# A change to a kernel

A Trainium2 kernel in raw Bass. Each change is traced through the code before it is run; then its result is given, and at the end why.

## The inputs

From the reference program:

~~~python
D_MODEL = 1024
BATCH = 1
SEQ = 256
DEPTH = 1
GRID_W = 64
CTX_LEN = 256
N_MIXERS = 2
MIXER_GDN = 0
MIXER_POOL = 1
N_DIRS = 2
GDN_HEADS = 8
GDN_HEAD_DIM = 128
GDN_KEY_DIM = GDN_HEADS * GDN_HEAD_DIM
GDN_VALUE_DIM = GDN_HEADS * GDN_HEAD_DIM
GDN_QKV_DIM = 2 * GDN_KEY_DIM + GDN_VALUE_DIM
GDN_AB_DIM = N_DIRS * 2 * GDN_HEADS
GDN_PROJ_DIM = GDN_QKV_DIM + GDN_VALUE_DIM + GDN_AB_DIM
CONV_W = 5
CHUNK = 64
POOL_WINDOWS = (2, 4, 8, 16)
POOL_GROUPS = len(POOL_WINDOWS)
POOL_GROUP_DIM = D_MODEL // POOL_GROUPS
N_EXPERTS = 16
EC_CAPACITY_FACTOR = 2
D_EXPERT = 2048
N_MOD = 6
RMS_EPS = 1e-6
DEPTH_2 = 2
Q_BLOCK = 128
D_RNN = 1024
N_RNN_BLOCKS = 8
RNN_BLOCK = D_RNN // N_RNN_BLOCKS
CONV_WIDTH = 4
LRU_C = 8.0
N_HEADS = 16
HEAD_DIM = 64
D_ATTN = N_HEADS * HEAD_DIM
D_FF = 2816
EPS = 1e-6
N_BRANCH = 2
OFF_LRU_X = 0
OFF_LRU_G = OFF_LRU_X + D_RNN
OFF_Q = OFF_LRU_G + D_RNN
OFF_K = OFF_Q + D_ATTN
OFF_V = OFF_K + D_ATTN
OFF_F = OFF_V + D_ATTN
def setup_inputs(seed=0):
    out = dict(first_inputs(seed))
    for name, value in second_inputs(seed + 1).items():
        if name != "x":
            out[name + "_2"] = value
    return out
def setup_inputs(seed=0):
    import zlib
    import numpy as np
    out = dict(_drawn_inputs(seed))
    spreads = {}
    factors = {'ctx': 4.091,
     'c_ctx': 8.0,
     'b_mod': 2.801,
     'norm_mix_g': 8.0,
     'norm_ffn_g': 8.0,
     'gdn_o_gain': 8.0,
     'g_ffn1_2': 4.462,
     'g_mix_2': 4.825,
     'b_gate_2': 8.0,
     'conv_b_2': 2.822,
     'b_a_2': 26.841,
     'b_x_2': 8.0,
     'g_q_2': 8.0,
     'g_k_2': 8.0,
     'g_ffn2_2': 5.088}
    for name, (base, spread) in spreads.items():
        noise = np.random.default_rng([zlib.crc32(name.encode()), seed]).standard_normal(out[name].shape)
        drawn = base * np.exp(spread * noise) if base else spread * noise
        out[name] = __import__('jax').numpy.asarray(drawn.astype(out[name].dtype))
    for name, factor in factors.items():
        out[name] = (out[name] * factor).astype(out[name].dtype)
    return out
~~~

## The kernel

This version passes the check below. Parts that the changes do not touch are left out, as marked.

~~~python
from contextlib import ExitStack
import concourse.bass as bass
from concourse import mybir
ALU = mybir.AluOpType
ACT = mybir.ActivationFunctionType
F32 = mybir.dt.float32
AX_X = mybir.AxisListType.X
P = 128
D = 1024
KC = D // P
T = 256
NT = T // P
# ... lines 13 to 26 left out
AH = 16
HD = 64
# ... lines 29 to 35 left out
C_CAUSAL = 7
# ... lines 37 to 46 left out
        self.sem = {n: ctx.enter_context(nc.semaphore(f"{stage}_{n}")) for n in per_turn}
        self.made = {n: 0 for n in per_turn}
    def next(self, name):
        self.made[name] += 1
        return self.sem[name]
    def value(self, turn, name, count):
        return turn * self.per[name] + count
# ... lines 54 to 65 left out
        def sb(name, shape):
            return ctx.enter_context(nc.sbuf_tensor(name, shape, F32))
        const = env.const
        ident = const[:, C_ID, :]
        ones = const[:, C_ONES, :]
        ring = env.ring
        ps = env.ps
# ... lines 73 to 79 left out
        uT = sb("uT", [P, KC, 2 * T])
# ... lines 81 to 87 left out
        gates = sb("gates", [P, 4, 16])
# ... lines 89 to 117 left out
        S = sb("state", [P, 2, P])
# ... lines 119 to 121 left out
        oT = sb("oT", [P, HEADS, T])
# ... lines 123 to 214 left out
            pe.wait_ge(pre.sem["xn"], 4)
# ... lines 216 to 229 left out
            pe.wait_ge(pre.sem["gates"], 1)
# ... lines 231 to 314 left out
                            pe.wait_ge(hs.sem["S"], hs.value(h, "S", 2 * (c - 1) + d + 1))
# ... lines 316 to 403 left out
                act.wait_ge(hs.sem["v_ps"], hs.value(h, "v_ps", 1))
# ... lines 405 to 426 left out
                act.wait_ge(hs.sem["o_ps"], hs.value(h, "o_ps", 1))
# ... lines 428 to 447 left out
                nc.vector.tensor_scalar(xrow[:, t, :], xrow[:, t, :], stat[:, 0, t:t + 1], None, ALU.mult).then_inc(pre.next("xn"), 1)
# ... lines 449 to 473 left out
            nc.vector.scalar_tensor_tensor(gates[:], gt1[:, 2], -1.0, alog[:].unsqueeze(1).to_broadcast((P, 4, 16)), ALU.mult, ALU.mult).then_inc(pre.next("gates"), 1)
# ... lines 475 to 489 left out
                def link(ins):
                    ins.then_inc(hs.next("dself"), 1)
                    dve.wait_ge(hs.sem["dself"], hs.value(h, "dself", hs.made["dself"]))
# ... lines 493 to 570 left out
                            nc.vector.tensor_copy(S[:, d, :], ps[2 + d][:, 0:P]).then_inc(hs.next("S"), 1)
                        else:
                            nc.vector.scalar_tensor_tensor(S[:, d, :], S[:, d, :], hsc[:, 4, u:u + 1], ps[2 + d][:, 0:P], ALU.mult, ALU.add).then_inc(hs.next("S"), 1)
# ... lines 574 to 604 left out
def first_block_moe(nc, env):
    a = env.inputs
    with ExitStack() as ctx:
        def sb(name, shape):
            return ctx.enter_context(nc.sbuf_tensor(name, shape, F32))
        const, ring, ps, hT, modT, vec = env.const, env.ring, env.ps, env.hT, env.modT, env.vec
        ident = const[:, C_ID, :]
        ones = const[:, C_ONES, :]
        S = EXPERTS * CAP
        G = 4
        GC = D // G
        uT = sb("moe_uT", [P, KC, T])
# ... lines 617 to 621 left out
        mx = sb("aff_stats", [P, 3, NT])
# ... lines 623 to 631 left out
        hid = sb("hidden", [P, 512])
# ... lines 633 to 732 left out
        def _(act):
# ... lines 734 to 738 left out
            for t in range(NT):
                nc.scalar.activation(aff[:, t, :], ps[1][:, t * EXPERTS:(t + 1) * EXPERTS], ACT.Exp, bias=mx[:, 0, t:t + 1],
                                              accum_out=mx[:, 1, t:t + 1]).then_inc(pre.next("m_exp"), 1)
# ... lines 742 to 757 left out
        def _(dve):
            def link(ins):
                ins.then_inc(pre.next("m_self"), 1)
                dve.wait_ge(pre.sem["m_self"], pre.made["m_self"])
# ... lines 762 to 776 left out
            for e in range(EXPERTS):
                if e % 2 == 0:
                    dve.wait_ge(pre.sem["rank_rows_ps"], e // 2 + 1)
                row = ps[(e // 2) % 8][:, (e % 2) * T:(e % 2 + 1) * T]
# ... lines 781 to 832 left out
def layer_plan():
# ... lines 834 to 836 left out
    for name, out, parts in (("w_down1_2", down1, (3, 3, 3, 3, 3, 3, 2, 2)), ("w_down2_2", down2, (4, 3, 3, 3, 3, 3, 3))):
        k = 0
        for n in parts:
# ... lines 840 to 850 stand in the diff
    assert len(plan) % NR == 0
    return plan
# ... lines 853 to 855 left out
V_FFN, V_MIX, V_BG, V_CW, V_CB, V_BA, V_BX, V_LAM, V_GQ, V_GK, V_BF, NVL = (0, 96), 8, 16, 32, 64, 72, 80, 88, 104, 105, 106, 107
# ... lines 857 to 867 left out
def second_block(nc, env, out):
    a = env.inputs
    with ExitStack() as ctx:
        def sb(name, shape):
            return ctx.enter_context(nc.sbuf_tensor(name, shape, F32))
        const, ring, ps, hT = env.const, env.ring, env.ps, env.hT
        ident = const[:, C_ID, :]
# ... lines 875 to 877 left out
        vl = sb("layer_vecs", [P, NVL])
        lam = sb("lru_softplus", [P, 5, KC])
# ... lines 880 to 886 stand in the diff
        xr = sb("lru_x", [P, KC, T])
        sqn = xr
        r = sb("lru_r", [P, KC, T])
        ig = sb("lru_i", [P, KC, T])
        la = xr
        gl = sb("lru_gelu", [P, KC, T])
        oT = uT
        sqb = sb("qk_squares", [P, 512])
        rnb = sb("rnorms", [P, 512])
# ... lines 896 to 914 stand in the diff
        def full_at(layer, i):
            return layer * (16 * LAYER_SLABS // NR) + 16 * (EXPERTS * EXPERT_SLABS // NR + (i % NR < EARLY_MOD) + i // NR + 1)
# ... lines 917 to 953 left out
        def _(pe):
# ... lines 955 to 958 left out
            with pe.Fori(0, LAYERS) as l:
                pe.wait_ge(ly.sem["layer_done"], ly.value(l, "layer_done", 1))
                slab = [0]
                def take():
                    i = slab[0]
                    pe.wait_ge(env.full[i % NR], full_at(l, i))
                    return ring[:, i % NR, :]
                def used(ins):
                    ins.then_inc(env.slab_free, 1)
                    slab[0] += 1
# ... lines 969 to 971 left out
                            pe.wait_ge(ly.sem["nsq"], ly.value(l, "nsq", 4 * n + k // 2 + 1))
                        i = nc.tensor.matmul(ps[0][:, 0:T], ones, sqn[:, k, :], start=(k == 0), stop=(k == KC - 1))
                    i.then_inc(ly.next("nsum_ps"), 1)
                    pe.wait_ge(ly.sem["xn"], ly.value(l, "xn", 8 * n + 8))
                def columns(x, bank_of, name, before):
                    w = take()
                    for b in range(2):
                        before(b)
                        bank = ps[bank_of(b)]
                        for j in (2 * b, 2 * b + 1):
                            for k in range(KC):
                                i = nc.tensor.matmul(bank[:, (j % 2) * T:(j % 2 + 1) * T], w[:, k * 512 + j * P:k * 512 + (j + 1) * P], x[:, k, :],
                                                     start=(j % 2 == 0 and k == 0), stop=(k == KC - 1), skip_group_check=True)
                        if b == 0:
                            i.then_inc(ly.next(name), 1)
                    return i
                def ffn(n):
                    banks = 2 * FC // 2
                    for s in range(banks // 2):
                        def before(b, s=s):
                            at = 2 * s + b - 4
                            if at >= 0:
                                if at < FC // 2:
                                    pe.wait_ge(ly.sem["gate_act"], ly.value(l, "gate_act", 11 * n + at + 1))
                                else:
                                    pe.wait_ge(ly.sem["hid"], ly.value(l, "hid", 11 * n + at - 11 + 1))
# ... lines 998 to 1002 left out
                        pe.wait_ge(ly.sem["hid"], ly.value(l, "hid", 11 * n + (k0 + nk - 1) // 2 + 1))
# ... lines 1004 to 1017 left out
                for s in range(4):
                    w = take()
                    for b in (2 * s, 2 * s + 1):
                        if b >= 4:
                            pe.wait_ge(ly.sem["qk_norm"], ly.value(l, "qk_norm", b - 3))
                        for j in range(2):
                            jj = 2 * (b % 2) + j
                            for k in range(KC):
                                i = nc.tensor.matmul(ps[b % 4][:, j * T:(j + 1) * T], w[:, k * 512 + jj * P:k * 512 + (jj + 1) * P], uT[:, k, :],
                                                     start=(j == 0 and k == 0), stop=(k == KC - 1), skip_group_check=True)
                        if b % 2 == 0:
                            i.then_inc(ly.next("qk_ps"), 1)
                        else:
# ... lines 1031 to 1036 stand in the diff
                        if s == 0 and t == 1:
                            qk_sums(7)
                        pe.wait_ge(ly.sem["qk_norm"], ly.value(l, "qk_norm", 5 + 2 * s + t))
                        for k in range(KC):
                            i = nc.tensor.matmul(ps[2 * s + t][:, :], uT[:, k, t * P:(t + 1) * P], w[:, k * 512:(k + 1) * 512], start=(k == 0), stop=(k == KC - 1))
# ... lines 1042 to 1122 stand in the diff
                    used(columns(xr, lambda b, s=s: 2 * s + b, "wo_ps", lambda b: None))
                norm(2)
                ffn(1)
                assert slab[0] == LAYER_SLABS
            pe.wait_ge(ly.sem["layer_done"], ly.value(LAYERS, "layer_done", 1))
            for t in range(NT):
                for k in range(KC):
                    i = nc.tensor.transpose(ps[2 * t + k // 4][:, (k % 4) * P:(k % 4 + 1) * P], hT[:, k, t * P:(t + 1) * P], ident)
                    if k % 4 == 3:
# ... lines 1132 to 1138 stand in the diff
            return env.slab_free, l * LAYER_SLABS + SLABS_BEFORE + first_slab + b // 2 + 1
        def through(l, i):
            return l * LAYER_SLABS + SLABS_BEFORE + i + 1
        def two(ap):
            return ap.rearrange("p (k t) -> p k t", k=2)
        @block.scalar
        def _(act):
            with act.Fori(0, LAYERS) as l:
                act.wait_ge(ly.sem["layer_done"], ly.value(l, "layer_done", 1))
                act.wait_ge(ly.sem["vl"], ly.value(l, "vl", 1))
# ... lines 1149 to 1153 left out
                    act.wait_ge(ly.sem["nsum_ps"], ly.value(l, "nsum_ps", n + 1))
# ... lines 1155 to 1159 left out
                act.wait_ge(ly.sem["l_self"], ly.value(l, "l_self", 3))
# ... lines 1161 to 1164 left out
                for b in range(8):
                    act.wait_ge(*bank_of_run(l, "qk_ps", b, S_QK))
# ... lines 1167 to 1169 left out
                    if b >= 1:
                        if b >= 2:
                            act.wait_ge(ly.sem["qk_norm"], ly.value(l, "qk_norm", b - 1))
                        nc.scalar.activation(rnb[:], ps[4 + (b - 1) % 2][:, :], ACT.Sqrt, bias=env.eps[:, 0:1], scale=1.0 / HD).then_inc(ly.next("qk_root"), 1)
# ... lines 1174 to 1232 stand in the diff
        def _(dve):
            dve.wait_ge(pre.sem["lvecs_ps"], 1)
            nc.vector.tensor_copy(vall[:], ps[0][:, 0:LAYERS * P].rearrange("p (l n) -> p l n", l=LAYERS)[:, :, 0:NVL]).then_inc(pre.next("lvecs"), 1)
            dve.wait_ge(pre.sem["lvecs"], 1)
            nc.vector.memset(mx[:, 0, 0, 0:1], 0.0).then_inc(ly.sem["layer_done"], 1)
            with dve.Fori(0, LAYERS) as l:
                dve.wait_ge(ly.sem["layer_done"], ly.value(l, "layer_done", 1))
                def link(ins):
                    ins.then_inc(ly.next("l_self"), 1)
                    dve.wait_ge(ly.sem["l_self"], ly.value(l, "l_self", ly.made["l_self"]))
                nc.vector.tensor_copy(vl[:], vall[:, bass.ds(l, 1), :].rearrange("p o n -> p (o n)")).then_inc(ly.next("vl"), 1)
                dve.wait_ge(ly.sem["vl"], ly.value(l, "vl", 1))
# ... lines 1245 to 1260 left out
                nc.vector.tensor_scalar(lam[:, 4, :], lam[:, 2, :], LRU_C / 2, None, ALU.mult).then_inc(ly.next("lam"), 1)
                def norm(n):
                    c0 = (V_FFN[0], V_MIX, V_FFN[1])[n]
                    dve.wait_ge(ly.sem["nroot"], ly.value(l, "nroot", n + 1))
                    link(nc.vector.reciprocal(rnb[:, 0:T], rnb[:, 0:T]))
                    for k in range(KC):
                        nc.vector.scalar_tensor_tensor(uT[:, k, :], hT[:, k, :], vl[:, c0 + k:c0 + k + 1], rnb[:, 0:T], ALU.mult, ALU.mult).then_inc(ly.next("xn"), 1)
                def ffn(n):
# ... lines 1269 to 1273 left out
                        nc.vector.tensor_tensor(hid[:, c:c + 2, :], two(ps[b % 4][:, :]), hid[:, c:c + 2, :], ALU.mult).then_inc(ly.next("hid"), 1)
                    dve.wait_ge(env.slab_free, through(l, S_DOWN_END[n]))
                    for c in range(4):
                        ins = nc.vector.scalar_tensor_tensor(hT[:, 2 * c:2 * c + 2, :], two(ps[4 + c][:, :]), 0.5, hT[:, 2 * c:2 * c + 2, :], ALU.mult, ALU.add)
# ... lines 1278 to 1283 left out
                for b in range(8):
                    dve.wait_ge(ly.sem["qk_root"], ly.value(l, "qk_root", b + 1))
                    link(nc.vector.reciprocal(rnb[:], rnb[:]))
# ... lines 1287 to 1318 stand in the diff
                    link(nc.vector.tensor_tensor(ig[:, sl, :], ig[:, sl, :], r[:, sl, :], ALU.mult))
                    for n in (2 * c, 2 * c + 1):
# ... lines 1321 to 1344 stand in the diff
                for b in range(4):
                    dve.wait_ge(*bank_of_run(l, "ya_ps", b, S_AO))
                    link(nc.vector.tensor_tensor(gates[:, 8 + 2 * b:10 + 2 * b, :], gates[:, 8 + 2 * b:10 + 2 * b, :], two(ps[4 + b][:, :]), ALU.mult))
                    nc.vector.tensor_tensor(xr[:, 2 * b:2 * b + 2, :], gates[:, 2 * b:2 * b + 2, :], gates[:, 8 + 2 * b:10 + 2 * b, :], ALU.add).then_inc(ly.next("m"), 1)
                for b in range(4):
                    dve.wait_ge(*bank_of_run(l, "wo_ps", b, S_WO))
                    nc.vector.tensor_tensor(hT[:, 2 * b:2 * b + 2, :], two(ps[b][:, :]), hT[:, 2 * b:2 * b + 2, :], ALU.add).then_inc(ly.next("res"), 1)
                norm(2)
                ffn(1).then_inc(ly.next("layer_done"), 1)
# ... lines 1354 to 1359 left out
def build(nc, inputs, out, stages="abc", dbg=None):
    env = Env()
    env.inputs = inputs
    with ExitStack() as ctx:
        env.ctx = ctx
        def sb(name, shape):
            return ctx.enter_context(nc.sbuf_tensor(name, shape, F32))
        env.const = sb("const_masks", [P, N_SHARED, P])
        env.ring = sb("slab_ring", [P, NR, SLAB])
        env.hT = sb("hT", [P, KC, T])
        env.modT = sb("modT", [P, 2, 48])
        env.vec = sb("vec_cols", [P, 216])
        env.eps = sb("eps_col", [P, 1])
        env.ps = [ctx.enter_context(nc.psum_tensor(f"bank{i}", [P, 512], F32)) for i in range(8)]
        env.full = [ctx.enter_context(nc.semaphore(f"slot_full{i}")) for i in range(NR)]
        env.slab_free = env.ctx.enter_context(nc.semaphore("slab_free"))
        env.stage_done = env.ctx.enter_context(nc.semaphore("stage_done"))
# ... lines 1377 to 1379 left out
        env.load = load
# ... lines 1381 to 1384 left out
        env.layer_prefetch = (lambda sp: layer_prefetch(nc, env, sp)) if "c" in stages else (lambda sp: None)
# ... lines 1386 to 1430 left out
def kernel(**inputs):
# ... lines 1432 to 1437 left out
    for name in _INS:
        arrays[f"in_{name}"] = _np.ascontiguousarray(inputs[name])
        aps[name] = nc.dram_tensor(f"in_{name}", arrays[f"in_{name}"].shape, _mybir.dt.float32, kind="ExternalInput").ap()
    arrays["in_masks"] = constants()
    aps["const"] = nc.dram_tensor("in_masks", arrays["in_masks"].shape, _mybir.dt.float32, kind="ExternalInput").ap()
# ... lines 1443 to 1446 left out
~~~

## The check

Each version is built for the chip and then run in the instruction-level simulator with its race detector on. The run must end, and the outputs must be finite and agree with the reference within bounds. A version can fail by a data race, a semaphore race, a deadlock, NaN or inf, wrong values, a read of memory that it has not written, or a refusal by the build. The simulator fills memory that was never written with NaN and refuses most reads of bytes that still belong to an earlier tile.

## Change 1, to the kernel above

~~~diff
--- before.py
+++ after.py
@@ -840,11 +840,13 @@
             out.append((name, "rows", k, n))
             k += n
         assert k == FC
-    w = [("w_in_2", "cols", 2 * D + n * 512, 512) for n in range(6)]
+    w = [("w_in_2", "cols", 2 * D + n * 512, 512) for n in range(4)]
     w += [("w_in_2", "cols", 5 * D, AH)]
+    w += [("w_in_2", "cols", 4 * D + n * 512, 512) for n in range(2)]
     w += [("w_in_2", "cols", n * 512, 512) for n in range(2)]
+    w += [("w_in_2", "cols", D, 512)]
     w += [("w_a_2", "blocks", 0, 8), ("w_x_2", "blocks", 0, 8)]
-    w += [("w_in_2", "cols", D + n * 512, 512) for n in range(2)]
+    w += [("w_in_2", "cols", D + 512, 512)]
     w += [("w_in_2", "cols", 5 * D + AH + n * 512, 512) for n in range(4)]
     w += [(name, "cols", n * 512, 512) for name in ("w_lru_out_2", "w_attn_out_2", "w_o_2") for n in range(2)]
     plan = up1 + down1 + w + up2 + down2
@@ -880,7 +882,7 @@
         uT = sb("layer_uT", [P, KC, T])
         hid = sb("ffn_hidden", [P, FC, T])
         gates = hid[:, 0:16, :]
-        Sx = hid[:, 16:22, :].rearrange("p a b -> p (a b)").rearrange("p (h c) -> p h c", h=4)
+        Sx = hid[:, 16:22, :].rearrange("p a b -> p (a b)").rearrange("p (b h c) -> p b h c", b=2, h=2)
         qn = sb("qnT", [P, KC, T])
         kn = sb("knT", [P, KC, T])
         vtok = sb("v_tokens", [P, NT, D])
@@ -896,19 +898,19 @@
         pT = sb("probsT", [P, 384])
         fg = sb("forget", [AH, 3, T])
         cumt = sb("cum_tokens", [P, NT, AH])
-        mx = sb("attn_stats", [P, 3, NT, 4])
+        mx = sb("attn_stats", [P, 2, 3, NT, 2])
         xrow = r[:].rearrange("p k t -> p (k t)")
         s_rows = ctx.enter_context(nc.semaphore("layer_rows_loaded"))
         s_out = ctx.enter_context(nc.semaphore("out_stored"))
         pre = Signals(nc, ctx, "out", {"rows_zero": 0, "lvecs_ps": 0, "lvecs": 0, "outT_ps": 0, "out_rows": 0})
         ly = Signals(nc, ctx, "layer", {
-            "layer_done": 1, "vl": 1, "l_self": 69, "nsq": 12, "nsum_ps": 3, "nroot": 3, "xn": 24,
+            "layer_done": 1, "vl": 1, "l_self": 77, "nsq": 12, "nsum_ps": 3, "nroot": 3, "xn": 24,
             "up_ps": 22, "gate_act": 22, "hid": 22, "res": 8,
             "qk_ps": 4, "qk_sq": 8, "qk_sum_ps": 8, "qk_root": 8, "qk_norm": 8, "v_ps": 2, "v_out": 4,
             "f_in": 1, "f_act": 3, "cum": 1, "cumT_ps": 1, "cumt": 1,
             "lx_ps": 2, "xr0": 4, "xr": 4, "ra_ps": 3, "r": 4, "ix_ps": 3, "i": 4, "lg_ps": 2, "lgelu": 4, "g_ps": 4, "gate": 8,
             "lam_y": 1, "lam": 1, "ix": 4, "lexp": 1, "ltanh": 1, "lsqrt": 1, "lru": 4,
-            "s_ps": 16, "s_masked": 4, "s_max": 4, "s_exp": 4, "p_norm": 4, "pT_ps": 16, "pT": 16, "o_ps": 4, "o_out": 4,
+            "s_ps": 8, "s_masked": 8, "s_max": 8, "s_exp": 8, "p_norm": 8, "pT_ps": 16, "pT": 16, "o_ps": 8, "o_out": 8,
             "yl_ps": 2, "ml": 4, "ya_ps": 2, "m": 4, "wo_ps": 2})
         stage = ctx.enter_context(ExitStack())
         block = stage.enter_context(nc.Block())
@@ -1031,6 +1033,10 @@
                             used(i)
                         if b >= 1:
                             qk_sums(b - 1)
+                w = take()
+                for k in range(KC):
+                    i = nc.tensor.matmul(ps[6][0:AH, 0:T], w[:, k * AH:(k + 1) * AH], uT[:, k, :], start=(k == 0), stop=(k == KC - 1))
+                used(i)
                 for s in range(2):
                     w = take()
                     for t in range(NT):
@@ -1042,81 +1048,100 @@
                         if t == 0:
                             i.then_inc(ly.next("v_ps"), 1)
                     used(i)
-                w = take()
+                def scores(p):
+                    if p:
+                        pe.wait_ge(ly.sem["s_masked"], ly.value(l, "s_masked", p))
+                    for lo, hi, q0 in ((0, P, 0), (P, 384, P)):
+                        for hh in range(2):
+                            r0 = hh * HD
+                            nc.tensor.matmul(ps[4 + hh][:, lo:hi], qn[r0:r0 + HD, p, q0:q0 + P], kn[r0:r0 + HD, p, 0:hi - lo],
+                                             start=(lo == 0), stop=False, skip_group_check=True)
+                    for lo, hi in ((0, P), (P, 384)):
+                        for hh in range(2):
+                            row = ident[0:AH, 2 * p + hh:2 * p + hh + 1].to_broadcast((AH, P))
+                            i = nc.tensor.matmul(ps[4 + hh][:, lo:hi], row, fg[:, 2, 0:hi - lo], start=False, stop=True, skip_group_check=True)
+                    i.then_inc(ly.next("s_ps"), 1)
+                def probs_transposed(p, hh):
+                    if hh == 0:
+                        pe.wait_ge(ly.sem["p_norm"], ly.value(l, "p_norm", p + 1))
+                    pe.wait_ge(ly.sem["pT"], ly.value(l, "pT", 2 * p + hh)) if p + hh else pe.wait_ge(ly.sem["cumt"], ly.value(l, "cumt", 1))
+                    for n in range(3):
+                        i = nc.tensor.transpose(ps[6][:, n * P:(n + 1) * P], Sx[:, p % 2, hh, n * P:(n + 1) * P], ident)
+                    i.then_inc(ly.next("pT_ps"), 1)
+                def head_out(p, hh):
+                    pe.wait_ge(ly.sem["pT"], ly.value(l, "pT", 2 * p + hh + 1))
+                    if hh == 0 and p >= 2:
+                        pe.wait_ge(ly.sem["o_out"], ly.value(l, "o_out", p - 1))
+                    h, r0 = 2 * p + hh, hh * HD
+                    ob = ps[7][r0:r0 + HD, (p % 2) * T:(p % 2 + 1) * T]
+                    nc.tensor.matmul(ob, vtok[:, 0, h * HD:(h + 1) * HD], pT[:, 0:T], start=True, stop=False, skip_group_check=True)
+                    i = nc.tensor.matmul(ob[:, P:], vtok[:, 1, h * HD:(h + 1) * HD], pT[:, T:384], start=False, stop=True, skip_group_check=True)
+                    if hh == 1:
+                        i.then_inc(ly.next("o_ps"), 1)
+                def with_pair(step, x, name, banks, before):
+                    w = take()
+                    if step < 8:
+                        scores(step)
+                    for j in range(4):
+                        if j % 2 == 0:
+                            before(j // 2)
+                        if step and j == 1:
+                            probs_transposed(step - 1, 0)
+                        elif step and j == 2:
+                            head_out(step - 1, 0)
+                            probs_transposed(step - 1, 1)
+                        elif step and j == 3:
+                            head_out(step - 1, 1)
+                        for k in range(KC):
+                            i = nc.tensor.matmul(ps[banks[j // 2]][:, (j % 2) * T:(j % 2 + 1) * T], w[:, k * 512 + j * P:k * 512 + (j + 1) * P], x[:, k, :],
+                                                 start=(j % 2 == 0 and k == 0), stop=(k == KC - 1), skip_group_check=True)
+                        if j == 1:
+                            i.then_inc(ly.next(name), 1)
+                    used(i)
+                def wait_v(s):
+                    return lambda b: pe.wait_ge(ly.sem["v_out"], ly.value(l, "v_out", 2 * s + b + 1))
+                def wait_n(name, n):
+                    return lambda b: pe.wait_ge(ly.sem[name], ly.value(l, name, n + b + 1))
+                pe.wait_ge(ly.sem["cum"], ly.value(l, "cum", 1))
                 pe.wait_ge(ly.sem["qk_norm"], ly.value(l, "qk_norm", 8))
-                for k in range(KC):
-                    i = nc.tensor.matmul(ps[4][0:AH, 0:T], w[:, k * AH:(k + 1) * AH], uT[:, k, :], start=(k == 0), stop=(k == KC - 1))
-                used(i)
-                def lx_before(b, s=0):
-                    pe.wait_ge(ly.sem["f_in"], ly.value(l, "f_in", 1)) if s == 1 else None
-                used(columns(uT, lambda b: 6 + b, "lx_ps", lambda b: None))
-                used(columns(uT, lambda b: 4 + b, "lx_ps", lambda b: lx_before(b, 1)))
+                for t in range(NT):
+                    i = nc.tensor.matmul(ps[6][:, t * AH:(t + 1) * AH], fg[:, 1, t * P:(t + 1) * P], ident[0:AH, 0:AH], start=(t == 0), stop=True,
+                                         skip_group_check=True)
+                i.then_inc(ly.next("cumT_ps"), 1)
+                with_pair(0, uT, "lx_ps", (0, 1), wait_v(0))
+                with_pair(1, uT, "lx_ps", (2, 3), wait_v(1))
+                with_pair(2, uT, "lg_ps", (0, 1), wait_n("xr", 0))
                 for which in range(2):
                     w = take()
                     for n in range(8):
+                        b = n // 2
                         if n % 2 == 0:
                             if which == 0:
-                                pe.wait_ge(ly.sem["xr"], ly.value(l, "xr", (n // 2) + 1))
-                                pe.wait_ge(ly.sem["v_out"], ly.value(l, "v_out", n // 2 + 1))
+                                pe.wait_ge(ly.sem["xr"], ly.value(l, "xr", 4))
+                                if b >= 2:
+                                    pe.wait_ge(ly.sem["lgelu"], ly.value(l, "lgelu", b - 1))
                             else:
-                                pe.wait_ge(ly.sem["xr"], ly.value(l, "xr", 4))
-                        i = nc.tensor.matmul(ps[4 * which + n // 2][:, (n % 2) * T:(n % 2 + 1) * T], w[:, n * P:(n + 1) * P], xr[:, n, :],
+                                pe.wait_ge(ly.sem["r"], ly.value(l, "r", b + 1))
+                        i = nc.tensor.matmul(ps[(2 + b) % 4][:, (n % 2) * T:(n % 2 + 1) * T], w[:, n * P:(n + 1) * P], xr[:, n, :],
                                              start=(n % 2 == 0), stop=True, skip_group_check=True)
                         if n % 2 == 1 and n < 7:
                             i.then_inc(ly.next(("ra_ps", "ix_ps")[which]), 1)
                     used(i)
-                for s in range(2):
-                    used(columns(uT, lambda b, s=s: 2 * s + b, "lg_ps", lambda b, s=s: pe.wait_ge(ly.sem["r"], ly.value(l, "r", 2 * s + b + 1))))
-                for s in range(4):
-                    used(columns(uT, lambda b, s=s: (4 + 2 * s + b) % 8, "g_ps",
-                                 lambda b, s=s: pe.wait_ge(ly.sem["i"], ly.value(l, "i", 2 * s + b + 1)) if s < 2 else pe.wait_ge(ly.sem["lgelu"], ly.value(l, "lgelu", 2 * (s - 2) + b + 1))))
-                pe.wait_ge(ly.sem["cum"], ly.value(l, "cum", 1))
-                pe.wait_ge(ly.sem["gate"], ly.value(l, "gate", 8))
-                for t in range(NT):
-                    i = nc.tensor.matmul(ps[7][:, t * AH:(t + 1) * AH], fg[:, 1, t * P:(t + 1) * P], ident[0:AH, 0:AH], start=(t == 0), stop=True,
-                                         skip_group_check=True)
-                i.then_inc(ly.next("cumT_ps"), 1)
-                for g in range(4):
-                    if g >= 1:
-                        pe.wait_ge(ly.sem["s_masked"], ly.value(l, "s_masked", g))
-                    for hh in range(4):
-                        h = 4 * g + hh
-                        r0, tile = (h % 2) * HD, h // 2
-                        row = ident[0:AH, h:h + 1].to_broadcast((AH, P))
-                        for lo, hi, q0 in ((0, P, 0), (P, 384, P)):
-                            nc.tensor.matmul(ps[hh][:, lo:hi], qn[r0:r0 + HD, tile, q0:q0 + P], kn[r0:r0 + HD, tile, 0:hi - lo],
-                                             start=(lo == 0), stop=False, skip_group_check=True)
-                            i = nc.tensor.matmul(ps[hh][:, lo:hi], row, fg[:, 2, 0:hi - lo], start=False, stop=True, skip_group_check=True)
-                        i.then_inc(ly.next("s_ps"), 1)
-                    pe.wait_ge(ly.sem["p_norm"], ly.value(l, "p_norm", g + 1))
-                    if g == 0:
-                        pe.wait_ge(ly.sem["cumt"], ly.value(l, "cumt", 1))
-                    for hh in range(4):
-                        h = 4 * g + hh
-                        r0 = (h % 2) * HD
-                        n = 4 * g + hh
-                        if n >= 2:
-                            pe.wait_ge(ly.sem["pT"], ly.value(l, "pT", n - 1))
-                        bank = ps[4 + n % 2]
-                        nc.tensor.transpose(bank[:, 0:P], Sx[:, hh, 0:P], ident)
-                        nc.tensor.transpose(bank[:, P:2 * P], Sx[:, hh, P:2 * P], ident)
-                        nc.tensor.transpose(bank[:, 2 * P:3 * P], Sx[:, hh, 2 * P:3 * P], ident).then_inc(ly.next("pT_ps"), 1)
-                        pe.wait_ge(ly.sem["pT"], ly.value(l, "pT", n + 1))
-                        if hh == 0 and g >= 2:
-                            pe.wait_ge(ly.sem["o_out"], ly.value(l, "o_out", g - 1))
-                        ob = ps[6 + g % 2][r0:r0 + HD, (hh // 2) * T:(hh // 2 + 1) * T]
-                        nc.tensor.matmul(ob, vtok[:, 0, h * HD:(h + 1) * HD], pT[:, 0:T], start=(hh < 2), stop=False, skip_group_check=True)
-                        i = nc.tensor.matmul(ob[:, P:], vtok[:, 1, h * HD:(h + 1) * HD], pT[:, T:384], start=False, stop=True, skip_group_check=True)
-                    i.then_inc(ly.next("o_ps"), 1)
-                for s in range(2):
-                    if s == 0:
-                        pe.wait_ge(ly.sem["s_masked"], ly.value(l, "s_masked", 4))
+                with_pair(3, uT, "lg_ps", (2, 3), wait_n("i", 0))
+                with_pair(4, uT, "g_ps", (0, 1), wait_n("i", 2))
+                with_pair(5, uT, "g_ps", (2, 3), wait_n("lgelu", 2))
+                with_pair(6, uT, "g_ps", (0, 1), wait_n("gate", 0))
+                with_pair(7, uT, "g_ps", (2, 3), wait_n("gate", 2))
+                def lo_before(b):
+                    if b == 0:
                         pe.wait_ge(ly.sem["lru"], ly.value(l, "lru", 4))
-                    used(columns(gl, lambda b, s=s: 2 * s + b, "yl_ps", lambda b: None))
+                    pe.wait_ge(ly.sem["gate"], ly.value(l, "gate", 5 + b))
+                with_pair(8, gl, "yl_ps", (0, 1), lo_before)
+                used(columns(gl, lambda b: 2 + b, "yl_ps", lambda b: pe.wait_ge(ly.sem["gate"], ly.value(l, "gate", 7 + b))))
                 for s in range(2):
                     if s == 0:
                         pe.wait_ge(ly.sem["pT"], ly.value(l, "pT", 16))
-                        pe.wait_ge(ly.sem["o_out"], ly.value(l, "o_out", 4))
+                        pe.wait_ge(ly.sem["o_out"], ly.value(l, "o_out", 8))
                     used(columns(oT, lambda b, s=s: 4 + 2 * s + b, "ya_ps", lambda b: None))
                 pe.wait_ge(ly.sem["m"], ly.value(l, "m", 4))
                 for s in range(2):
@@ -1132,7 +1157,7 @@
                         i.then_inc(pre.next("outT_ps"), 1)
         S_UP = (0, 11 + 8 + 17 + 6)
         S_DOWN_END = (11 + 8 - 1, LAYER_SLABS - 1)
-        S_QK, S_V, S_F, S_LX, S_WA, S_WX, S_LG, S_G, S_LO, S_AO, S_WO = 19, 23, 25, 26, 28, 29, 30, 32, 36, 38, 40
+        S_QK, S_F, S_V, S_LX, S_LG0, S_WA, S_WX, S_LG1, S_G, S_LO, S_AO, S_WO = 19, 23, 24, 26, 28, 29, 30, 31, 32, 36, 38, 40
         def bank_of_run(l, name, b, first_slab, before=0):
             if b % 2 == 0:
                 return ly.sem[name], ly.value(l, name, before + b // 2 + 1)
@@ -1174,59 +1199,104 @@
                 act.wait_ge(ly.sem["qk_sum_ps"], ly.value(l, "qk_sum_ps", 8))
                 act.wait_ge(ly.sem["qk_norm"], ly.value(l, "qk_norm", 7))
                 nc.scalar.activation(rnb[:], ps[5][:, :], ACT.Sqrt, bias=env.eps[:, 0:1], scale=1.0 / HD).then_inc(ly.next("qk_root"), 1)
-                for b in range(4):
-                    act.wait_ge(*bank_of_run(l, "v_ps", b, S_V))
-                    nc.scalar.activation(vtok[:, b % 2, (b // 2) * 512:(b // 2 + 1) * 512], ps[b][:, :], ACT.Copy).then_inc(ly.next("v_out"), 1)
                 act.wait_ge(ly.sem["f_in"], ly.value(l, "f_in", 1))
                 for n, (f, s, b) in enumerate(((ACT.Abs, 1.0, 0.0), (ACT.Exp, -1.0, 0.0), (ACT.Ln, 1.0, 1.0))):
                     src = fg[:, 0, :] if n == 0 else fg[:, 1, :]
                     nc.scalar.activation(fg[:, 1, :], src, f, scale=s, bias=b).then_inc(ly.next("f_act"), 1)
                     act.wait_ge(ly.sem["f_act"], ly.value(l, "f_act", n + 1))
                 for b in range(4):
+                    act.wait_ge(*bank_of_run(l, "v_ps", b, S_V))
+                    nc.scalar.activation(vtok[:, b % 2, (b // 2) * 512:(b // 2 + 1) * 512], ps[b][:, :], ACT.Copy).then_inc(ly.next("v_out"), 1)
+                def exps(p):
+                    act.wait_ge(ly.sem["s_max"], ly.value(l, "s_max", p + 1))
+                    for hh in range(2):
+                        for t, (lo, hi) in enumerate(((0, P), (P, 384))):
+                            i = nc.scalar.activation(Sx[:, p % 2, hh, lo:hi], Sx[:, p % 2, hh, lo:hi], ACT.Exp, bias=mx[:, p % 2, 1, t, hh:hh + 1], accum_out=mx[:, p % 2, 2, t, hh:hh + 1])
+                    i.then_inc(ly.next("s_exp"), 1)
+                def probs_out(p, hh):
+                    act.wait_ge(ly.sem["pT_ps"], ly.value(l, "pT_ps", 2 * p + hh + 1))
+                    nc.scalar.activation(pT[:], ps[6][:, 0:384], ACT.Copy).then_inc(ly.next("pT"), 1)
+                def heads_out(p):
+                    act.wait_ge(ly.sem["o_ps"], ly.value(l, "o_ps", p + 1))
+                    nc.scalar.activation(oT[:, p, :], ps[7][:, (p % 2) * T:(p % 2 + 1) * T], ACT.Copy).then_inc(ly.next("o_out"), 1)
+                def lx_out(b):
                     act.wait_ge(*bank_of_run(l, "lx_ps", b, S_LX))
                     for j in range(2):
                         n = 2 * b + j
-                        i = nc.scalar.activation(xr[:, n, :], ps[(6, 7, 4, 5)[b]][:, j * T:(j + 1) * T], ACT.Identity,
+                        i = nc.scalar.activation(xr[:, n, :], ps[b][:, j * T:(j + 1) * T], ACT.Identity,
                                                  scale=vl[:, V_CW + 24 + n:V_CW + 25 + n], bias=vl[:, V_CB + n:V_CB + n + 1])
                     i.then_inc(ly.next("xr0"), 1)
-                for which, (dst, bias, name, dn, s) in enumerate(((r, V_BA, "ra_ps", "r", S_WA), (ig, V_BX, "ix_ps", "i", S_WX))):
+                def lg_out(b):
+                    act.wait_ge(ly.sem["lg_ps"], ly.value(l, "lg_ps", b // 2 + 1)) if b % 2 == 0 else act.wait_ge(env.slab_free, through(l, (S_LG0, S_LG1)[b // 2]))
+                    nc.scalar.activation(gl[:, 2 * b:2 * b + 2, :], two(ps[b][:, :]), ACT.Gelu_apprx_tanh).then_inc(ly.next("lgelu"), 1)
+                def rx_out(which):
+                    dst, bias, name, dn, s = ((r, V_BA, "ra_ps", "r", S_WA), (ig, V_BX, "ix_ps", "i", S_WX))[which]
                     for b in range(4):
                         act.wait_ge(ly.sem[name], ly.value(l, name, b + 1)) if b < 3 else act.wait_ge(env.slab_free, through(l, s))
                         for j in range(2):
                             n = 2 * b + j
-                            i = nc.scalar.activation(dst[:, n, :], ps[4 * which + b][:, j * T:(j + 1) * T], ACT.Sigmoid, bias=vl[:, bias + n:bias + n + 1])
+                            i = nc.scalar.activation(dst[:, n, :], ps[(2 + b) % 4][:, j * T:(j + 1) * T], ACT.Sigmoid, bias=vl[:, bias + n:bias + n + 1])
                         i.then_inc(ly.next(dn), 1)
-                for b in range(4):
-                    act.wait_ge(*bank_of_run(l, "lg_ps", b, S_LG))
-                    nc.scalar.activation(gl[:, 2 * b:2 * b + 2, :], two(ps[b][:, :]), ACT.Gelu_apprx_tanh).then_inc(ly.next("lgelu"), 1)
-                for b in range(8):
+                def gate_out(b):
                     act.wait_ge(*bank_of_run(l, "g_ps", b, S_G))
                     for j in range(2):
                         n = 2 * b + j
-                        i = nc.scalar.activation(gates[:, n, :], ps[(4 + b) % 8][:, j * T:(j + 1) * T], ACT.Sigmoid, bias=vl[:, V_BG + n:V_BG + n + 1])
+                        i = nc.scalar.activation(gates[:, n, :], ps[b % 4][:, j * T:(j + 1) * T], ACT.Sigmoid, bias=vl[:, V_BG + n:V_BG + n + 1])
                     i.then_inc(ly.next("gate"), 1)
-                act.wait_ge(ly.sem["lam"], ly.value(l, "lam", 1))
-                act.wait_ge(ly.sem["r"], ly.value(l, "r", 4))
-                act.wait_ge(ly.sem["ix"], ly.value(l, "ix", 4))
-                for n in range(KC):
-                    i = nc.scalar.activation(la[:, n, :], r[:, n, :], ACT.Exp, scale=lam[:, 3, n:n + 1])
-                i.then_inc(ly.next("lexp"), 1)
-                for n in range(KC):
-                    i = nc.scalar.activation(r[:, n, :], r[:, n, :], ACT.Tanh, scale=lam[:, 4, n:n + 1])
-                i.then_inc(ly.next("ltanh"), 1)
-                act.wait_ge(ly.sem["ltanh"], ly.value(l, "ltanh", 1))
-                nc.scalar.activation(r[:], r[:], ACT.Sqrt).then_inc(ly.next("lsqrt"), 1)
-                for g in range(4):
-                    act.wait_ge(ly.sem["s_max"], ly.value(l, "s_max", g + 1))
-                    for hh in range(4):
-                        for t, (lo, hi) in enumerate(((0, P), (P, 384))):
-                            i = nc.scalar.activation(Sx[:, hh, lo:hi], Sx[:, hh, lo:hi], ACT.Exp, bias=mx[:, 1, t, hh:hh + 1], accum_out=mx[:, 2, t, hh:hh + 1])
-                    i.then_inc(ly.next("s_exp"), 1)
-                    for hh in range(4):
-                        act.wait_ge(ly.sem["pT_ps"], ly.value(l, "pT_ps", 4 * g + hh + 1))
-                        nc.scalar.activation(pT[:], ps[4 + hh % 2][:, 0:384], ACT.Copy).then_inc(ly.next("pT"), 1)
-                    act.wait_ge(ly.sem["o_ps"], ly.value(l, "o_ps", g + 1))
-                    nc.scalar.activation(oT[:, 2 * g:2 * g + 2, :], two(ps[6 + g % 2][:, :]), ACT.Copy).then_inc(ly.next("o_out"), 1)
+                def decay_rates():
+                    act.wait_ge(ly.sem["lam"], ly.value(l, "lam", 1))
+                    act.wait_ge(ly.sem["r"], ly.value(l, "r", 4))
+                    act.wait_ge(ly.sem["ix"], ly.value(l, "ix", 4))
+                    for n in range(KC):
+                        i = nc.scalar.activation(la[:, n, :], r[:, n, :], ACT.Exp, scale=lam[:, 3, n:n + 1])
+                    i.then_inc(ly.next("lexp"), 1)
+                def decay_tanh():
+                    for n in range(KC):
+                        i = nc.scalar.activation(r[:, n, :], r[:, n, :], ACT.Tanh, scale=lam[:, 4, n:n + 1])
+                    i.then_inc(ly.next("ltanh"), 1)
+                def decay_root():
+                    act.wait_ge(ly.sem["ltanh"], ly.value(l, "ltanh", 1))
+                    nc.scalar.activation(r[:], r[:], ACT.Sqrt).then_inc(ly.next("lsqrt"), 1)
+                exps(0)
+                lx_out(0)
+                lx_out(1)
+                exps(1)
+                probs_out(0, 0)
+                lx_out(2)
+                probs_out(0, 1)
+                heads_out(0)
+                lx_out(3)
+                exps(2)
+                probs_out(1, 0)
+                lg_out(0)
+                probs_out(1, 1)
+                heads_out(1)
+                lg_out(1)
+                rx_out(0)
+                rx_out(1)
+                exps(3)
+                decay_rates()
+                probs_out(2, 0)
+                lg_out(2)
+                probs_out(2, 1)
+                heads_out(2)
+                lg_out(3)
+                for step in range(4, 8):
+                    if step > 4:
+                        gate_out(2 * (step - 4) - 1)
+                    if step == 5:
+                        decay_root()
+                    exps(step)
+                    if step == 4:
+                        decay_tanh()
+                    probs_out(step - 1, 0)
+                    gate_out(2 * (step - 4))
+                    probs_out(step - 1, 1)
+                    heads_out(step - 1)
+                gate_out(7)
+                probs_out(7, 0)
+                probs_out(7, 1)
+                heads_out(7)
                 norm(2)
                 ffn(1)
         @block.vector
@@ -1287,32 +1357,45 @@
                     dst, g = (qn, V_GQ) if b < 4 else (kn, V_GK)
                     nc.vector.scalar_tensor_tensor(dst[:, 2 * (b % 4):2 * (b % 4) + 2, :], two(ps[b % 4][:, :]), vl[:, g:g + 1], two(rnb[:]), ALU.mult, ALU.mult).then_inc(ly.next("qk_norm"), 1)
                 dve.wait_ge(env.slab_free, through(l, S_F))
-                nc.vector.tensor_scalar(fg[:, 0, :], ps[4][0:AH, 0:T], vl[0:AH, V_BF:V_BF + 1], None, ALU.add).then_inc(ly.next("f_in"), 1)
+                nc.vector.tensor_scalar(fg[:, 0, :], ps[6][0:AH, 0:T], vl[0:AH, V_BF:V_BF + 1], None, ALU.add).then_inc(ly.next("f_in"), 1)
                 dve.wait_ge(ly.sem["f_act"], ly.value(l, "f_act", 3))
                 link(nc.vector.scalar_tensor_tensor(fg[:, 0, :], fg[:, 0, :], 0.0, fg[:, 1, :], ALU.min, ALU.subtract))
                 link(nc.vector.tensor_tensor_scan(fg[:, 1, :], const[0:AH, C_ONES2:C_ONES2 + 2, :].rearrange("p a b -> p (a b)"), fg[:, 0, :], 0.0, ALU.mult, ALU.add))
                 nc.vector.tensor_scalar(fg[:, 2, :], fg[:, 1, :], -1.0, None, ALU.mult).then_inc(ly.next("cum"), 1)
-                for b in range(4):
+                def taps(b):
                     dve.wait_ge(ly.sem["xr0"], ly.value(l, "xr0", b + 1))
                     for j in range(3):
                         o = 3 - j
                         for m in range(2):
                             n = 2 * b + m
-                            i = nc.vector.scalar_tensor_tensor(xr[:, n, o:T], ps[(6, 7, 4, 5)[b]][:, m * T:(m + 1) * T - o], vl[:, V_CW + 8 * j + n:V_CW + 8 * j + n + 1], xr[:, n, o:T], ALU.mult, ALU.add)
+                            i = nc.vector.scalar_tensor_tensor(xr[:, n, o:T], ps[b][:, m * T:(m + 1) * T - o], vl[:, V_CW + 8 * j + n:V_CW + 8 * j + n + 1], xr[:, n, o:T], ALU.mult, ALU.add)
                         if j < 2:
                             link(i)
                         else:
                             i.then_inc(ly.next("xr"), 1)
-                for c in range(4):
-                    dve.wait_ge(ly.sem["i"], ly.value(l, "i", c + 1))
-                    if c == 3:
-                        dve.wait_ge(env.slab_free, through(l, S_WX))
-                    nc.vector.tensor_tensor(ig[:, 2 * c:2 * c + 2, :], ig[:, 2 * c:2 * c + 2, :], xr[:, 2 * c:2 * c + 2, :], ALU.mult).then_inc(ly.next("ix"), 1)
-                dve.wait_ge(ly.sem["cumT_ps"], ly.value(l, "cumT_ps", 1))
-                nc.vector.tensor_copy(cumt[:], ps[7][:, 0:NT * AH].rearrange("p (t h) -> p t h", t=NT)).then_inc(ly.next("cumt"), 1)
-                dve.wait_ge(ly.sem["cumt"], ly.value(l, "cumt", 1))
+                def masked(p):
+                    dve.wait_ge(ly.sem["s_ps"], ly.value(l, "s_ps", p + 1))
+                    if p >= 2:
+                        dve.wait_ge(ly.sem["pT_ps"], ly.value(l, "pT_ps", 2 * (p - 1)))
+                    sx, m = Sx[:, p % 2], mx[:, p % 2]
+                    for hh in range(2):
+                        h = 2 * p + hh
+                        nc.vector.scalar_tensor_tensor(sx[:, hh, 0:P], ps[4 + hh][:, 0:P], cumt[:, 0, h:h + 1], const[:, C_CAUSAL + 1, :], ALU.add, ALU.add)
+                        i = nc.vector.scalar_tensor_tensor(sx[:, hh, P:384], ps[4 + hh][:, P:384], cumt[:, 1, h:h + 1], const[:, C_CAUSAL:C_CAUSAL + 2, :].rearrange("p a b -> p (a b)"), ALU.add, ALU.add)
+                    i.then_inc(ly.next("s_masked"), 1)
+                    dve.wait_ge(ly.sem["s_masked"], ly.value(l, "s_masked", p + 1))
+                    nc.vector.reduce_max(m[:, 0, 0, :], sx[:, :, 0:P], AX_X)
+                    link(nc.vector.reduce_max(m[:, 0, 1, :], sx[:, :, P:384], AX_X))
+                    nc.vector.tensor_scalar(m[:, 1], m[:, 0], -1.0, None, ALU.mult).then_inc(ly.next("s_max"), 1)
+                def normed(p):
+                    sx, m = Sx[:, p % 2], mx[:, p % 2]
+                    dve.wait_ge(ly.sem["s_exp"], ly.value(l, "s_exp", p + 1))
+                    link(nc.vector.reciprocal(m[:, 2], m[:, 2]))
+                    nc.vector.tensor_tensor(sx[:, :, 0:P], sx[:, :, 0:P], m[:, 2, 0, :].unsqueeze(2).to_broadcast((P, 2, P)), ALU.mult)
+                    nc.vector.tensor_tensor(sx[:, :, P:384], sx[:, :, P:384], m[:, 2, 1, :].unsqueeze(2).to_broadcast((P, 2, 2 * P)), ALU.mult).then_inc(ly.next("p_norm"), 1)
                 def lru(c):
                     if c == 0:
+                        dve.wait_ge(ly.sem["lgelu"], ly.value(l, "lgelu", 4))
                         dve.wait_ge(ly.sem["lsqrt"], ly.value(l, "lsqrt", 1))
                     sl = slice(2 * c, 2 * c + 2)
                     link(nc.vector.scalar_tensor_tensor(r[:, sl, :], la[:, sl, :], 1.0, r[:, sl, :], ALU.add, ALU.mult))
@@ -1321,24 +1404,37 @@
                         i = nc.vector.tensor_tensor_scan(r[:, n, :], la[:, n, :], ig[:, n, :], 0.0, ALU.mult, ALU.add)
                     link(i)
                     nc.vector.tensor_tensor(gl[:, sl, :], gl[:, sl, :], r[:, sl, :], ALU.mult).then_inc(ly.next("lru"), 1)
-                for g in range(4):
-                    for hh in range(4):
-                        h = 4 * g + hh
-                        dve.wait_ge(ly.sem["s_ps"], ly.value(l, "s_ps", 4 * g + hh + 1))
-                        if g >= 1 and hh == 0:
-                            dve.wait_ge(ly.sem["pT_ps"], ly.value(l, "pT_ps", 4 * g))
-                        nc.vector.scalar_tensor_tensor(Sx[:, hh, 0:P], ps[hh][:, 0:P], cumt[:, 0, h:h + 1], const[:, C_CAUSAL + 1, :], ALU.add, ALU.add)
-                        i = nc.vector.scalar_tensor_tensor(Sx[:, hh, P:384], ps[hh][:, P:384], cumt[:, 1, h:h + 1], const[:, C_CAUSAL:C_CAUSAL + 2, :].rearrange("p a b -> p (a b)"), ALU.add, ALU.add)
-                    i.then_inc(ly.next("s_masked"), 1)
-                    dve.wait_ge(ly.sem["s_masked"], ly.value(l, "s_masked", g + 1))
-                    nc.vector.reduce_max(mx[:, 0, 0, :], Sx[:, :, 0:P], AX_X)
-                    link(nc.vector.reduce_max(mx[:, 0, 1, :], Sx[:, :, P:384], AX_X))
-                    nc.vector.tensor_scalar(mx[:, 1], mx[:, 0], -1.0, None, ALU.mult).then_inc(ly.next("s_max"), 1)
-                    lru(g)
-                    dve.wait_ge(ly.sem["s_exp"], ly.value(l, "s_exp", g + 1))
-                    link(nc.vector.reciprocal(mx[:, 2], mx[:, 2]))
-                    nc.vector.tensor_tensor(Sx[:, :, 0:P], Sx[:, :, 0:P], mx[:, 2, 0, :].unsqueeze(2).to_broadcast((P, 4, P)), ALU.mult)
-                    nc.vector.tensor_tensor(Sx[:, :, P:384], Sx[:, :, P:384], mx[:, 2, 1, :].unsqueeze(2).to_broadcast((P, 4, 2 * P)), ALU.mult).then_inc(ly.next("p_norm"), 1)
+                dve.wait_ge(ly.sem["cumT_ps"], ly.value(l, "cumT_ps", 1))
+                nc.vector.tensor_copy(cumt[:], ps[6][:, 0:NT * AH].rearrange("p (t h) -> p t h", t=NT)).then_inc(ly.next("cumt"), 1)
+                dve.wait_ge(ly.sem["cumt"], ly.value(l, "cumt", 1))
+                masked(0)
+                normed(0)
+                taps(0)
+                taps(1)
+                masked(1)
+                normed(1)
+                taps(2)
+                taps(3)
+                masked(2)
+                normed(2)
+                for c in range(4):
+                    dve.wait_ge(ly.sem["i"], ly.value(l, "i", c + 1))
+                    if c == 3:
+                        dve.wait_ge(env.slab_free, through(l, S_WX))
+                    nc.vector.tensor_tensor(ig[:, 2 * c:2 * c + 2, :], ig[:, 2 * c:2 * c + 2, :], xr[:, 2 * c:2 * c + 2, :], ALU.mult).then_inc(ly.next("ix"), 1)
+                for p in (3, 4):
+                    masked(p)
+                    normed(p)
+                masked(5)
+                normed(5)
+                lru(0)
+                masked(6)
+                normed(6)
+                lru(1)
+                lru(2)
+                masked(7)
+                normed(7)
+                lru(3)
                 for b in range(4):
                     dve.wait_ge(*bank_of_run(l, "yl_ps", b, S_LO))
                     nc.vector.tensor_tensor(gates[:, 2 * b:2 * b + 2, :], gates[:, 2 * b:2 * b + 2, :], two(ps[b][:, :]), ALU.mult).then_inc(ly.next("ml"), 1)
~~~

### Trace

1. Hunks, in order.
 - Plan: q/k/v slabs, with the forget slab moved before v; first gate slab of `w_in_2` ("D") moved before `w_a_2`, `w_x_2`.
 - `Sx` becomes [P, b=2, h=2, 384]; `mx` becomes [P,2,3,NT,2].
 - Counts: `l_self` 77; `s_ps`, `s_masked`, `s_max`, `s_exp`, `p_norm`, `o_ps`, `o_out` 8.
 - PE: forget product to bank 6; `scores` on banks 4/5, transposes on 6, outputs on 7, columns on 0-3, through `with_pair`.
 - Slab constants; Activation order; Vector order.

2. Slabs. w: qkv first 4 are q,k (19-22), forget 23, v 24-25, lx 26-27, lg0 28, wa 29, wx 30, lg1 31, g 32-35, lo 36-37, ao 38-39, wo 40-41. `S_QK, S_F, S_V...` matches. PE take order: 4 qk, F, 2 v, lx, lx, lg0, wa, wx, lg1, g×4, lo (step 8), lo, ao, wo. It matches. v columns: the old plan's n=4,5 gave 2D+2048=4D, the new one 4D+n*512, equal.

3. Counts against `per`. `s_ps`: steps 0-7, 8. `pT_ps`: 16. `o_ps`: one per p, 8. `lx_ps`: one per `with_pair` at j==1, 2. `lg_ps` 2, `g_ps` 4, `yl_ps` 1+1. `ra_ps`/`ix_ps` 3. `l_self`: `link` per pair was 1 (max) + 1 (reciprocal) for 4 groups = 8, now 8 pairs = 16; 69+8=77. Agrees.

4. Bank 6 at the forget product. Is bank 6 free of earlier use? `qk_sums` is in left-out lines; the Activation reads `ps[4 + (b - 1) % 2]`, so sums use banks 4/5. Before that, bank 6 belonged to the ffn down result `ps[4 + c]`, read by Vector into `hT`; `norm(1)` waits `xn` which Vector issues after those residual reads in queue order, and `norm`'s squares read `hT`. PE passes `pe.wait_ge(ly.sem["xn"], ... 8 * n + 8)` first. Vector is strict FIFO and `xn` comes later, so bank 6 is clear.

5. Where does the last `qk_sums(7)` sit? In the v loop: `if s == 0 and t == 1: qk_sums(7)`, followed by `qk_norm` waits 6..8 for banks 1..3. Vector order: qk_norm 8, then wait `through(S_F)`, then `f_in`. PE's F matmul precedes qk_sums(7) with no wait on it. No cycle.

6. cumT into bank 6: PE waits `cum` 1, which follows `f_in` (Vector reads bank 6). `with pe.wait_ge "qk_norm" 8`. Activation: `f_in` wait, three `f_act`, then v copies. The v copies need PE v, already issued before cum wait. `f_act` needs only Vector. Vector needs `f_act` 3. No cycle. Does `fg[:,2]` completion precede scores? `cum` is on the `fg[:,2]` write. Good.

7. Scores(0) on banks 4, 5: last readers are the Activation roots of `ps[4]`,`ps[5]`; `qk_norm` 8 follows `qk_root` 8. Rows alternate: qn[0:64] and qn[64:128] go to different banks 4 and 5, so different row tiles never write one bank from those. Then the bias matmul with K=16 rows at row group 0 writes `ps[4+hh]`, including bank 5, just written by the rows-64 tile. The Trainium skill's PSUM page says two TensorE writes from different row tiles of one tiling mode into one bank × quadrant raise a collision. Sequence: q-matmul (bank 4 rows 0-63), (bank 5 rows 64-127), (4), (5), then row (bank 4), row (bank 5, rows 0-31), row 4, row 5. The old code likewise put q-matmul at r0=64 immediately followed by the row matmul into the same bank `ps[hh]`; the new order spaces them more. The page also says MATMULs complete in order. No new exposure.
 Flags: bank 4+hh, lo==0 start=True clears the bank, then P:384 start=False overwrites on clear bits, then bias accumulates on both. `start` for the second p clears again. Correct. Shape 256 for kn[0:256].

8. Outputs: `ob = ps[7][r0:r0+64, (p%2)*T...]`. start=True at each p, hh, clears bits of the whole bank for those quadrants. For p, hh: first matmul start=True over 256 columns; second start=False adds to ob[:,128:256], whose bits are set by the first. The other half (p-1) is complete, data kept. Is bank 7 being written by PE while Activation reads the p-1 half? `head_out(p,0)` waits `o_out` only for p>=2, value p-1. At p=2: o_out 1, meaning pair 0 was read. Pair 1's `heads_out(1)` read of bank 7, columns 256:512, all 128 partitions, may run while PE writes pair 2 at columns 0:256 of bank 7. A same-bank conflict? The old code used banks `6 + g % 2` for alternating groups, so that wait depth was across banks. Here both halves share bank 7.

9. Does some other wait order heads_out(p-1) before head_out(p,0)? `head_out(p,0)` waits `pT >= 2p+1`, incremented by `probs_out(p,0)` on Activation. Activation order: heads_out(0) comes before probs_out(1,0); heads_out(1) before probs_out(2,0); heads_out(2) before exps(4), probs_out(3,0); in the loop heads_out(step-1) ends the step, before the next probs_out. The Activation queue is FIFO, and `pT`'s increment fires after heads_out(p-1) issued earlier. The queue is strict FIFO; back-to-back ACTIVATEs overlap by about 93 ns, yet PE's wait for the later `pT` increment covers the earlier read too. The reads themselves of PSUM come in order. A race detector might track engine order; p=1 case: heads_out(0), lx_out(3), exps(2), probs_out(1,0), then PE. Bytes are disjoint in every case, and the same bytes are covered by the `o_out` wait: p reuses p-2's half, with `o_out` p-1. Closed in practice by the in-order queue.

10. Bank 6: probs_transposed(p,hh) waits `pT` >= 2p+hh, i.e. the previous copy out; at p=hh=0 waits `cumt` 1. pT buffer: Activation's probs_out(p,hh) overwrites `pT` after `pT_ps` 2p+hh+1. Did head_out(p,hh-1) finish reading pT? PE issues head_out(p,0) before probs_transposed(p,1), in-order completion, so `pT_ps` covers it. For (p,0): head_out(p-1,1) at j=3 of the previous step precedes. Good. The old code had this too.

11. `Sx` reuse: masked(p) writes buffer p%2 after `pT_ps` 2(p-1), both transposes of p-2. Good. The first: masked(0) and masked(1) overwrite hid[16:22]; ffn(0)'s down matmuls were consumed. `mx[p%2]`: reads by exps(p-2) done since normed. Good. Is `gates` = hid[0:16] disjoint: yes. `[:, p % 2]` with shape [P,2,384]; `reduce_max(m[:,0,0,:])` of sx[:, :, 0:P] gives [P,2]. `m[:,1]` shape [P,2,2], a legal operand.

12. Banks 0-3 users. Steps: 
 - step 0 banks 0,1 wait v_out 1,2; v bank b read by Act b. bank 0→v_out1, bank 1→2. Step 1: banks 2,3 wait 3,4. ok.
 - step 2 lg0 on 0,1 waits xr 1,2 (Vector taps read banks 0,1 after Act's xr0). ok.
 - ra: banks (2+b)%4: 2,3,0,1. xr>=4 frees 2,3; b=2,3 wait lgelu 1,2. ok.
 - ix: same banks, r>=b+1. ok.
 - step 3 lg1 on 2,3: wait i 1,2 ok. step 4 g on 0,1: i 3,4 ok. step 5 on 2,3: lgelu 3,4. step 6 on 0,1: gate 1,2. step 7: gate 3,4. step 8 on 0,1: gate 5,6; last 7,8. ok.
 - wo banks 0-3: PE waits `m` 4, after the yl reads. ya banks 4-7: pT 16, o_out 8, and banks 4/5 by s_masked 8, implied through p_norm.

13. Deadlock walk.
 PE step 0: scores(0), cols lx0. Vector: masked(0) needs cumt, s_ps1. normed(0) needs exps(0), first in Act after v copies. Then taps(0) needs xr0 1 from lx_out(0).
 PE step 1: scores(1) waits s_masked 1; j0; probs_T(0,0) waits p_norm 1; head_out(0,0) waits pT 1, Act probs_out(0,0), preceded by exps(1): s_max 2, Vector masked(1) after taps(0), taps(1), needing lx_out(0),(1), done. lx_out(1) needs slab 26 used, at step 0's end. masked(1) needs s_ps 2, issued. Good. Then lx_out(2) needs lx_ps 2, which increments at step 1's j==1 end. PE: head_out(0,0) at j==2 comes after it. probs_T(0,1) needs pT 1. fine. Then probs_out(0,1), then PE head_out(0,1), o_ps 1, heads_out(0), lx_out(3) needs slab 27 used.
 Step 2: scores(2) waits s_masked 2. before(0): xr 1. j1: probs_T(1,0) needs p_norm 2: done after exps(1). exps(2) needs s_max 3: Vector taps(2), taps(3), masked(2), fine. probs_out(1,0); lg_out(0) needs lg_ps 1 (j==1 end); PE before(1) at j=2 waits xr 2, fine. probs_out(1,1), heads_out(1), lg_out(1), slab 28.
 ra: waits xr 4, lgelu 1,2; ok. rx_out(0), rx_out(1); PE ix waits r. Fine.

14. Step 3: scores(3) waits s_masked 3. before(0): i 1. probs_T(2,0): p_norm 3 — normed(2) needs exps(2), done. head_out(2,0) waits pT 5: Act exps(3) needs s_max 4: Vector ix loop waits i 1..4 and S_WX, then masked(3): s_ps 4, pT_ps 4; good. decay_rates waits ix 4, r 4. Writes `la`=`xr`: readers are PE ra/ix (slab S_WX used, waited by Vector before `ix` 4) and Vector ix. Good. Then probs_out(2,0), lg_out(2) needs lg_ps 2, etc.
 Step 4: scores(4) s_masked 4; before i 3,4; probs_T(3,0) p_norm 4: exps(3) done. pT 7: Act exps(4): s_max 5: masked(4) needs pT_ps 6: probs_T(2,1), done. Good. decay_tanh after exps(4). gate_out(0) after probs_out(3,0): g_ps 1 at step 4. ok.

15. decay_tanh overwrites r, which Act exp read earlier; between them Act waits for `pT_ps` 6, which PE gives after its wait for `pT` 5, incremented after those reads. It was in the old order, immediately adjacent. decay_root waits ltanh. lru(0) waits lgelu 4, lsqrt 1. Vector: masked(5), normed(5), lru(0). decay_root comes before exps(5), needed by normed(5). No cycle. masked(6) after lru(0). Step 5: Act gate_out(1) first, needs slab 32, then exps(5) needs masked(5) with `pT_ps` 8, by step 4. PE step 5: before lgelu 3: lg_out(2). Good.
 Step 8: PE `lo_before(0)` waits `lru` 4 before j=0, with no `probs_transposed(7,0)` yet. `lru` 4 needs lru(3), which follows normed(7), needing exps(7). Act: exps(7) follows gate_out(5) and heads_out(6): from step 7 head_out(6,1), issued. gate_out(5) uses slab 34, used in step 6. exps(7) needs masked(7): s_ps 8 and pT_ps 12: done. Then `gate` 5: gate_out(4) in step 6; gate 6: gate_out(5) in step 7's start. Then at step 8's end, lo uses gate 7: gate_out(6), after probs_out(6,0), step 7. gate 8: gate_out(7), after heads_out(6); needs slab 35. Fine.

16. Vector's xr reuse: `m` writes xr after ya; la readers lru on the same engine. oT=`uT`: is `heads_out(p)` writing `oT[:, p, :]` while PE still reads `uT`? Line `oT = uT` stands at 893 of the printed kernel. Before the change, Activation wrote `oT` only in the attention phase, after PE waited `gate` 8, so all columns(uT) were done. Now heads_out(0) writes uT[:, 0, :] during step 1, after o_ps 1 (before j==3's product of step 1), while PE's j==3 of step 1 and steps 2-7 read `uT[:, 0, :]` through `x[:, k, :]` for k=0. Is `oT` reassigned anywhere in the diff? Hunks at 880-886 and 896-914 leave `oT = uT` alone; line 893 lies between them and is unchanged.

17. Any later rename? `head_out` and `heads_out(p)` write `oT[:, p, :]`, p=0..7. The shown slice 888-895 includes `oT = uT` and is not in the diff. In the gap between hunks nothing changes. So the write of `oT[:, 0, :]` waits on `o_ps` 1 only; the PE product j==3 of step 1 reads `uT[:, 0, :]` right after `head_out(0,1)`, ordered by nothing. Steps 2, 3 and up to 7 then read attention output in place of normalized input, giving wrong values too. The race on step 1 j=3 is unordered on both sides.

18. Weighing. Everything else traced closes; the alias of `oT` on `uT` does not. It is an unordered write against a PE read, and the race detector would meet it at the first pair, before any output comparison. Wrong gate values would follow later. The forecast is a data race.

Verdict before the run: it fails with a data race (chance of passing: 3 in 100).

### Result

The version failed with a data race.

~~~text
RaceCondition: Single-core race (core 0)
WRITE(layer_uT) without proper synchronization with prior op READ(layer_uT) which is PE instruction #5337, but this WRITE is only synchronized with PE instructions through #5336.
Prior Instruction I-3583 :  PE Matmult out=[dt.float32@bank3_set+256:[[512, 128], [1, 256]]] in=[dt.float32@layer_uT_set:[[2048, 128], [1, 256]], dt.float32@slab_ring_set+12672:[[24576, 128], [1, 128]]] start_tensor_calc=False stop_tensor_calc=False tile_size=(128, 128) tile_position=(0, 0) 
Current Instruction I-5091 : ACT Activation wait:S[layer_o_ps]>=R[Activation_tmp_4970] out=[dt.float32@layer_uT_set:[[2048, 128], [1, 256]]] in=[dt.float32@bank7_set:[[512, 128], [1, 256]], 0, 1, 0] func=ActivationFunctionType.Copy  update:S[layer_o_out]++1
~~~

## Trying a fix

Steps 16 and 17 found it: I-5091 is `heads_out(0)` writing `layer_uT` after `layer_o_ps`, synchronized through PE #5336. I-3583, PE #5337, on `bank3_set+256` is step 1's product at j==3. `oT` needs storage already dead: `qn[:, p, :]`, last read by `scores(p)`.

~~~diff
--- before.py
+++ after.py
@@ -893,5 +893,5 @@
         la = xr
         gl = sb("lru_gelu", [P, KC, T])
-        oT = uT
+        oT = qn
         sqb = sb("qk_squares", [P, 512])
         rnb = sb("rnorms", [P, 512])
~~~

`scores(p)` precedes the `o_ps` increment that `heads_out(p)` awaits, and each pair writes only its own slice of `qn`, so later scores keep their queries. The next layer's `qk_norm` writes follow Vector's wait for the `ya_ps` products. Shape and space stay equal. The risk is a second fault behind the first, in the reordered banks or in left-out lines; the walk of waits found none. Chance of passing: 86 in 100.

The patched version passed the check.

The run confirms the cause and, as the patch is a single line, that line as its cure in the simulator; the patched version was not run on a chip. It adds no wait and keeps the interleaving, so it gives up no overlap and no part of the change. That nothing else reads `qn` late rests partly on left-out lines. A buffer of its own for `oT` would also remove the alias, if SBUF has room for it; that was not tried.

## Why change 1 failed

The deciding rule is that no write may replace bytes before the last read, through any alias, that still needs their old contents; it follows from the code and the message. Before the change, PE issued every column product of `uT` ahead of attention, so `o_ps` came after all those reads.

A chip is harmed too: `with_pair(3, ...)` waits for `i` 1, which Activation gives after `heads_out(0)`, so steps 3 to 7 read attention output in tile 0 on every schedule.

The trace in hindsight. Steps 16 and 17 decided it. Step 15 is false where it says "exps(7) follows gate_out(5) and heads_out(6)": in the loop `exps(step)` comes before `heads_out(step - 1)`, so `exps(7)` follows `heads_out(5)`, and `heads_out(6)` comes after it. The absence of a cycle there still holds. Step 17 is false where it says that `head_out` writes `oT`: `head_out` writes bank 7, and only `heads_out` writes `oT`; its conclusion stands. Step 4 rested on left-out lines for the users of bank 6, and step 9's order on bank 7 rested on the Activation queue. The patched version passed with both unchanged, which settles them for the simulator only.

To carry over. When products are interleaved with another phase, list every alias of their operand buffers and check that each write through an alias is ordered after the last moved read that still needs the old contents, not only after its own producer.
